# A change to a kernel

A Trainium2 kernel in Tile. Each change is traced through the code before it is run; then its result is given, and at the end why.

## The inputs

From the reference program:

~~~python
D_MODEL = 1024
BATCH = 1
SEQ = 512
DEPTH = 1
N_MIXERS = 2
N_META = 16
FOX_HEADS = 16
FOX_HEAD_DIM = D_MODEL // FOX_HEADS
FOX_Q_BLOCK = 128
HGRN_EXPAND = 128
HGRN_HEADS = D_MODEL // HGRN_EXPAND
HGRN_DK = HGRN_EXPAND
HGRN_DV = D_MODEL // HGRN_HEADS
HGRN_CHUNK = 64
FFN_HIDDEN = -(-8 * D_MODEL // (3 * 256)) * 256
N_FOX = (DEPTH + N_MIXERS - 1) // N_MIXERS
N_HGRN = DEPTH // N_MIXERS
EPS = 1e-6
CHUNK = 64
D_CONV = D_MODEL
CONV_K = 31
SSM_EXPAND = 2
D_INNER = SSM_EXPAND * D_MODEL
SSM_HEADDIM = 64
SSM_HEADS = D_INNER // SSM_HEADDIM
SSM_GROUPS = 4
SSM_HPG = SSM_HEADS // SSM_GROUPS
SSM_STATE = 128
SSM_CONV_K = 4
N_BRANCHES = 2
IN_GLU = 2 * D_CONV
IN_Z = D_INNER
IN_XBC = D_INNER + 2 * SSM_GROUPS * SSM_STATE
IN_DT = SSM_HEADS
IN_GATE = N_BRANCHES * D_MODEL
D_IN_PROJ = IN_GLU + IN_Z + IN_XBC + IN_DT + IN_GATE
MOE_GROUPS = 8
MOE_EXPERTS_PER_GROUP = 8
N_EXPERTS = MOE_GROUPS * MOE_EXPERTS_PER_GROUP
MOE_TOP_K = 2
D_FF_EXPERT = D_MODEL // 2
def setup_inputs(seed=0):
    out = dict(first_inputs(seed))
    for name, value in second_inputs(seed + 1).items():
        if name != "x":
            out[name + "_2"] = value
    return out
def setup_inputs(seed=0):
    import zlib
    import numpy as np
    out = dict(_drawn_inputs(seed))
    spreads = {}
    factors = {'attn_norm': 6.557,
     'ffn_norm': 3.544,
     'fox_q_norm': 8.0,
     'fox_k_norm': 8.0,
     'b_ada_2': 2.958,
     'norm1_g_2': 7.913,
     'cv_dw_b_2': 8.0,
     'cv_ln_g_2': 8.0,
     'cv_ln_b_2': 8.0,
     'ssm_conv_b_2': 8.0,
     'd_skip_2': 168.803,
     'ssm_norm_g_2': 8.0,
     'norm2_g_2': 6.317,
     'b_grp_2': 8.0,
     'b_er_2': 8.0,
     'final_g_2': 23.86}
    for name, (base, spread) in spreads.items():
        noise = np.random.default_rng([zlib.crc32(name.encode()), seed]).standard_normal(out[name].shape)
        drawn = base * np.exp(spread * noise) if base else spread * noise
        out[name] = jnp.asarray(drawn.astype(out[name].dtype))
    for name, factor in factors.items():
        out[name] = (out[name] * factor).astype(out[name].dtype)
    return out
~~~

## The kernel

This version passes the check below. Parts that the changes do not touch are left out, as marked.

~~~python
import itertools
from contextlib import ExitStack
import concourse.bass as bass
import concourse.tile as tile
from concourse import mybir
from concourse._compat import with_exitstack
F32 = mybir.dt.float32
F32R = mybir.dt.float32r
I32 = mybir.dt.int32
U32 = mybir.dt.uint32
AF = mybir.ActivationFunctionType
OP = mybir.AluOpType
# ... lines 13 to 23 left out
class Stream:
    def __init__(self, K, raw, parts, look):
        self.K, self.raw_n, self.parts_n, self.look = K, raw, parts, look
# ... lines 27 to 71 left out
    def fill(self, splits=9):
        i = self.n_get
        while self.n_dma < min(i + self.raw_n, len(self.src)):
            self._dma(self.n_dma)
            self.n_dma += 1
        while self.n_split < min(i + self.look + 1, len(self.src), splits + self.n_get):
            list(self._steps(self.n_split, 1))
            self.n_split += 1
    def get(self, fill=True):
# ... lines 81 to 84 left out
        self.raw.pop(i - 1, None)
        h, l = self.parts.pop(i)
        return h, l, self.raw[i]
class Kern:
# ... lines 89 to 92 left out
        self.ps = p("ps", space=PSUM)
# ... lines 94 to 102 left out
    def bank(self, tag, shape=(128, 512), bufs=None):
        n = {"A": 4, "B": 2, "C": 1, "E": 1}[tag]
        return self.ps.tile(list(shape), F32, name="ps" + tag, tag=tag, bufs=n)
# ... lines 106 to 142 left out
    def flush(self):
        while self.pend:
# ... lines 145 to 159 left out
    def form_b(self, x, nk, nfb, evac, raw_hook=None, halves=False):
# ... lines 161 to 164 left out
        for fb, ts_ in parts:
            acc = {t: self.bank("A") for t in ts_}
# ... lines 167 to 179 left out
    def form_a(self, x, nk, n256, evac, n_last=None):
        xh, xl = x
        for fb in range(n256):
            acc = [self.bank("A") for _ in range(2)]
# ... lines 184 to 252 left out
    def consts(self):
# ... lines 254 to 259 left out
        nc.gpsimd.affine_select(self.ident, self.ones[:, 0:128], pattern=[[-1, 128]], compare_op=OP.is_equal,
                                fill=0.0, base=0, channel_multiplier=1)
# ... lines 262 to 268 left out
        nc.gpsimd.affine_select(m, self.ones[:, 0:128], pattern=[[-1, 128]], compare_op=OP.is_ge,
                                fill=0.0, base=0, channel_multiplier=1)
        nc.vector.tensor_scalar(self.maskr, m, 1.0, -NEG, op0=OP.subtract, op1=OP.mult)
        nc.gpsimd.affine_select(self.tri, self.ones, pattern=[[1, 512]], compare_op=OP.is_ge,
                                fill=0.0, base=0, channel_multiplier=-1)
FILLS = [(s[0], int(s[1])) for s in "v0 g0 v1 g1 v2 g2 g3 v3 g4 g5 g6 g7".split()]
COUNTS = "214421131401113131122243120021003000"
def first_block(K, a, mod):
# ... lines 277 to 305 left out
    b = K.bank("B", (128, KD))
# ... lines 307 to 341 left out
    def meta_norm():
# ... lines 343 to 347 left out
        def fin():
            b = K.bank("B", (128, KD, NM))
# ... lines 350 to 373 left out
    def qk_evac(fb, t, acc):
# ... lines 375 to 378 left out
        def fin():
            qn = got[0]
            b = K.bank("B", (128, 4, 128))
# ... lines 382 to 390 left out
    def raw_hook(fb, kb, raw):
# ... lines 392 to 400 left out
        if kb == 3:
            s4 = K.t2([128, 512])
            nc.scalar.copy(s4, pm)
            def fin():
                b = K.bank("B", (NM, 512))
                nc.tensor.matmul(b, K.gsum, s4, start=True, stop=True)
                kn = qk_norm(b, NM)()
                def fin2():
                    b2 = K.bank("B", (128, 4, NM))
# ... lines 410 to 429 left out
    def logits(w):
        lf = K.t4([16, L])
        pf = K.narrow((w[:, 0:4], w[:, 4:8]), x, 16, K.t2)
        pfm = K.bank("B", (NM, NM))
# ... lines 434 to 447 left out
    def csum1(lf, lft):
        b = K.bank("B", (128, NT + 1, 16))
# ... lines 450 to 454 left out
    def csum2(lft, cT):
# ... lines 456 to 459 left out
        bm = K.bank("B", (16, NM))
# ... lines 461 to 467 left out
    def csum3(cT):
        b = K.bank("B", (128, NT, 16))
# ... lines 470 to 483 left out
    def value(q):
        ms = slice(q * 256, (q + 1) * 256)
        ws = []
        pm = K.bank("B", (128, 256))
# ... lines 488 to 494 left out
        for t in range(NT):
# ... lines 496 to 498 left out
            for kb, (h, l, _) in enumerate(ws):
# ... lines 500 to 505 left out
                if t == 0 and kb:
                    b = K.bank("B", (NM, 256))
# ... lines 508 to 544 left out
    def scores(u):
# ... lines 546 to 548 left out
        sc = [K.bank("A") for _ in range(2)]
        off = 0 if big else NM
        ka, kl = kp[m], kb[m % 2]
        qa = qp.pop(u)
# ... lines 553 to 568 left out
    def soft(u):
        m, i = units[u]
        w = 128 * (i + 1)
        sc = st.pop(u)
# ... lines 573 to 597 left out
    def norm(u):
        m, i = units[u]
        w = 128 * (i + 1)
        P, rs, rm = st.pop(u)
# ... lines 602 to 607 left out
    def ptrans(u):
        m, i = units[u]
        P = st.pop(u)
# ... lines 611 to 613 left out
        for g in range(0, len(blks), 4):
# ... lines 615 to 617 left out
            b = K.bank("B", (128, 4, 128))
# ... lines 619 to 631 left out
    def pv(u):
        m, i = units[u]
        pt, ptm = st.pop(u)
# ... lines 635 to 653 left out
    def put_o():
        m = whole.pop(0)
# ... lines 656 to 660 left out
    def need(*f):
        while len(fills) > sum(nf[FILLS.index(f) + 1:]):
            next(fills.pop(0))
# ... lines 664 to 674 left out
    while K.pend:
        if len(fills) > sum(nf[1:]):
            next(fills.pop(0))
        K.tick()
    for u in range(nu + 4):
# ... lines 680 to 694 left out
        for _ in range(min(int(COUNTS[u]), len(fills))):
            next(fills.pop(0))
# ... lines 697 to 701 left out
    while whole:
        put_o()
    while fills:
        next(fills.pop(0))
# ... lines 706 to 710 left out
    K.form_b(K.X, KD, 2, norm_evac(K, gain), halves=True)
    K.flush()
def norm_evac(K, gain):
# ... lines 714 to 716 left out
    def evac(fb, t, acc):
# ... lines 718 to 727 left out
        if fb == 1 and t % 2:
            rr = K.tiny([128, 2])
            def scale():
# ... lines 731 to 734 left out
                two.extend((n[t - 1 + e], K.diag(rr[:, e:e + 1]), t - 1 + e) for e in range(2))
# ... lines 736 to 745 left out
def ffn(K, a, mix):
# ... lines 747 to 749 left out
    for half, n in ((0, 6), (1, 5)):
        g = {}
        def evac(m, acc):
# ... lines 753 to 757 left out
            else:
                j = 2 * q + e - 2
                y = K.t2([128, S])
                nc.vector.tensor_tensor(y, g.pop(j), acc, op=OP.mult)
                K.split(hh[:, j], hl[:, j], y)
        if half == 0 and mix:
            mods, credit = mod_steps(K, a), [0.0]
            def tick():
                credit[0] += MOD_RATE
                while credit[0] >= 1:
# ... lines 768 to 787 left out
    K.scb = K.con.tile([128, KD], F32, name="scb")
    K.mod = K.dr.tile([6 * D], F32, name="mod")
# ... lines 790 to 797 left out
        nc.vector.tensor_scalar(K.scb, th, 0.5, None, op0=OP.mult)
    K.later(20, fin)
def mod_steps(K, a):
# ... lines 801 to 823 left out
    for r in range(3):
        acc = [K.tp.tile([128, D], F32, name="row", tag="row", bufs=K.nrow) for _ in range(2)]
        for k in range(KD):
            for i in range(2):
                load()
                c, w = K.scb[:, k:k + 1], raws.pop(0)
# ... lines 830 to 834 left out
        K.later(3, lambda r=r, acc=acc: sums(r, acc))
# ... lines 836 to 838 left out
def mixer_consts(K, a):
# ... lines 840 to 851 left out
    K.cols = c.tile([128, 64], F32, name="cols")
    K.cw31 = c.tile([128, 8, 31], F32, name="cw31")
    K.cw4 = c.tile([128, 24, 4], F32, name="cw4")
    n2 = K.const.tile([128, 24], F32, name="n2c")
    K.A2, K.B2 = n2[:, 0:8], n2[:, 8:16]
    def turn():
        b = K.bank("B", (128, 64))
        nc.tensor.transpose(b, st, K.ident[0:64, 0:64])
        nc.scalar.copy(K.cols, b)
        b = K.bank("B", (128, 4, 6))
# ... lines 862 to 866 left out
        b = K.bank("B", (128, 8, 43))
# ... lines 868 to 873 left out
    K.dsk = c.tile([128, 16], F32, name="dsk")
# ... lines 875 to 877 left out
    K.dtb = c.tile([32, 1], F32, name="dtb")
    nc.gpsimd.dma_start(K.dtb, a["dt_bias_2"][0].rearrange("(p o) -> p o", o=1))
    K.alog = c.tile([128, 32], F32, name="alog")
    nc.gpsimd.dma_start(K.alog, a["a_log_2"][0].rearrange("(o n) -> o n", o=1).to_broadcast([128, 32]))
def mixer_in(K, a):
# ... lines 883 to 893 left out
    B1.append(K.big.tile([4, 4, 128], F32R, name="four"))
# ... lines 895 to 897 left out
    def part(fb, t, acc):
# ... lines 899 to 913 left out
        def scale():
# ... lines 915 to 924 left out
            two.extend((qa[t - 1 + e], K.diag(p[:, e:e + 1]), t - 1 + e) for e in range(2))
# ... lines 926 to 944 left out
def mixer(K, a):
# ... lines 946 to 958 left out
    def tick_bg():
        for i in range(2):
            credit[i] += rate[i]
            while credit[i] >= 1:
                credit[i] -= 1
                if bg[i] and next(bg[i][0], 0) == 0:
                    bg[i].pop(0)
    K.on_tick = tick_bg
# ... lines 967 to 999 left out
    def dt1():
        b = K.bank("B", (128, NT, 32))
# ... lines 1002 to 1006 left out
    def dt2():
        b = K.bank("B", (128, NT, 32))
        mm(b, K.tri[:, 0:128], ad, start=True, stop=True)
        s_.activation(nacs, b, AF.Copy, scale=-1.0)
        b = K.bank("B", (128, NT, 32))
# ... lines 1012 to 1051 left out
    def evac_u(q, e, acc):
# ... lines 1053 to 1060 left out
        v_.scalar_tensor_tensor(pad[:, 30:], th, 1.0, hold.pop(m), op0=OP.add, op1=OP.mult)
# ... lines 1062 to 1097 left out
    def ssd(g):
        d = gr[g]
        while not all(i in d for i in range(6)):
# ... lines 1101 to 1113 left out
        b = K.bank("B", (128, 4, 128))
# ... lines 1115 to 1118 left out
        b = K.bank("B", (128, 3, 128))
# ... lines 1120 to 1126 left out
        def xtr(c):
            b = K.bank("B", (128, 8, 64))
# ... lines 1129 to 1151 left out
        def seg(m):
            for e in range(2):
                r = 2 * m + e
                b = K.bank("B", (128, 4, 128))
# ... lines 1156 to 1169 left out
        def out(m):
# ... lines 1171 to 1175 left out
            Wt.pop(2 * m), Wt.pop(2 * m + 1)
# ... lines 1177 to 1179 left out
            E = Eb.pop(m)
# ... lines 1181 to 1208 left out
        while ("z", 0) not in d:
# ... lines 1210 to 1215 left out
        while ("z", 1) not in d:
# ... lines 1217 to 1221 left out
        while ("z", 2) not in d:
# ... lines 1223 to 1225 left out
        while ("z", 3) not in d:
# ... lines 1227 to 1269 left out
        def f():
            also()
            next(gen, None)
        K.on_tick = f
# ... lines 1274 to 1276 left out
    def tick_ssd():
        tick_bg()
        if not cur and ready:
            cur.append(ready.pop(0))
        credit[2] += rate[2]
        while credit[2] >= 1:
            credit[2] -= 1
            if cur and next(cur[0], 0) == 0:
                cur.pop()
    def finish(g):
        while isinstance(gr[g], dict):
            K.tick()
    K.on_tick = tick_ssd
# ... lines 1290 to 1294 left out
    def ln():
        while bg[0] or bg[1]:
# ... lines 1297 to 1333 left out
        while gr:
# ... lines 1335 to 1341 left out
    for kind, g in MIX:
# ... lines 1343 to 1353 left out
        else:
            finish(g)
            K.form_a(lists(gr.pop(g)), 4, 4, evac_w(g))
# ... lines 1357 to 1361 left out
    while bg[0] or bg[1]:
# ... lines 1363 to 1365 left out
    K.on_tick = None
# ... lines 1367 to 1372 left out
    K.form_a((K.Cols([u[0] for u in uu]), K.Cols([u[1] for u in uu])), KD, 4, evac_cv)
# ... lines 1374 to 1377 left out
NOV = 32
UNITS = (2, 4, 2, 4, 2, 4, 2, 4, 2, 4, 2, 4, 2, 4, 2, 4, 4, 4, 4, 4)
NU = len(UNITS)
# ... lines 1381 to 1385 left out
def small(K, shape, dt=F32):
    return K.rk.tile(list(shape), dt, name="sm", tag="sm", bufs=18)
def interleaved(x, n):
    return x.rearrange("p (h c k) -> p h k c", h=2, k=n)
def moe_consts(K, a):
# ... lines 1391 to 1398 left out
    K.cb = P("cb", (128, 72))
    p_.dma_start(K.cb[:, 0:8], a["b_grp_2"][0].rearrange("(o n) -> o n", o=1).to_broadcast([128, 8]))
    p_.dma_start(K.cb[:, 8:72], a["b_er_2"][0].rearrange("(o n) -> o n", o=1).to_broadcast([128, 64]))
    K.G2 = P("G2", (128, D))
    p_.dma_start(K.G2, K.mod[5 * D:6 * D].rearrange("(o n) -> o n", o=1).to_broadcast([128, D]))
    K.iof = P("iof", (128, 128))
    p_.iota(K.iof, pattern=[[1, 128]], base=0, channel_multiplier=0, allow_small_or_imprecise_dtypes=True)
    K.ioc = P("ioc", (128, 1))
    p_.iota(K.ioc, pattern=[[0, 1]], base=0, channel_multiplier=1, allow_small_or_imprecise_dtypes=True)
    K.trs = P("trs", (128, 128), F32R)
    p_.tensor_tensor(K.trs, K.tri[:, 0:128], K.ident, op=OP.subtract)
    K.onr = P("onr", (128, 128), F32R)
# ... lines 1411 to 1418 left out
        v_.tensor_tensor(K.cb, K.cb, b, op=OP.add)
# ... lines 1420 to 1422 left out
    K.wr = wr
    K.lg = P("lg", (128, NT, 72))
    K.tot = P("tot", (128, NT, NE), F32R)
    nt = lambda name: P(name, (128, NT))
    K.gm, K.m1, K.m2 = [P(name, (128, NT, 8)) for name in ("gm", "m1", "m2")]
    K.el = P("el", (128, NT, 8))
    K.wt = [nt("wt0"), nt("wt1")]
    K.o0 = rk.tile([128, NT, 128], F32, name="o0", tag="o0", bufs=1)
    K.Z = rk.tile([128, KD, S], F32, name="z")
    K.gb = []
    K.keys, K.okeys, K.places = [P(name, (128, NT, 2)) for name in ("keys", "okeys", "places")]
    K.key, K.okey, K.place = [[x[:, :, n] for n in range(2)] for x in (K.keys, K.okeys, K.places)]
    K.eid = P("eid", (128, NT, 2))
    K.rks = P("rks", (128, NT, 2))
    K.comb = P("comb", (NE, 1))
    K.offc = P("offc", (NE, 1))
    p_.tensor_scalar(K.offc, K.ioc[0:NE], FIRST, AHEAD, op0=OP.is_lt, op1=OP.mult)
    p_.tensor_tensor(K.offc, K.offc, K.ioc[0:NE], op=OP.subtract)
def mix_out(K, a):
# ... lines 1442 to 1448 left out
    def turn(t, fb):
        b = K.bank("B", (128, 4, 128))
# ... lines 1451 to 1515 left out
    K.form_b(K.X, KD, 2, evac, lambda *_: K.R and K.R.fill(ahead.pop(0)), halves=True)
# ... lines 1517 to 1574 left out
def ranks(K):
# ... lines 1576 to 1585 left out
    for n in (2, 4):
        us = [u for u in range(NU) if UNITS[u] == n]
        while us:
            d = us[1] - us[0] if len(us) > 1 else 1
            m = 1
            while m < len(us) and us[m] - us[m - 1] == d:
                m += 1
            nc.gpsimd.iota(first[:, RANK[us[0]]:RANK[us[0]] + m * n].rearrange("p (m n) -> p m n", n=n),
                           pattern=[[128 * d, m], [128 // n, n]], base=128 * us[0] + 4096 * (n == 2),
# ... lines 1595 to 1606 left out
    v_.tensor_reduce(K.comb, first, axis=AX.X, op=OP.add)
# ... lines 1608 to 1611 left out
    K.lst = K.cb[:, 0:NE].bitcast(I32)
    v_.tensor_copy(K.lst, b[:, 0])
# ... lines 1614 to 1629 left out
def first_gather(K, ts):
    mm = K.nc.tensor.matmul
    for k in range(KD):
        new = k == 4 * len(K.gb)
        if new:
            K.gb.append(K.bank("A", (128, 4, 128)))
# ... lines 1636 to 1640 left out
def places(K, o, rel, ts, tile=None):
# ... lines 1642 to 1658 left out
    v_.tensor_tensor(ex, K.el, bc(K.m1), op=OP.subtract)
# ... lines 1660 to 1671 left out
    v_.tensor_tensor(K.wt[0], es, dn, op=OP.mult)
    v_.tensor_tensor(K.wt[1], x2, dn, op=OP.mult)
class Ring:
    def __init__(self, K, a):
        self.K, self.a = K, a
        self.order = [(u, w, h, i) for u, n in enumerate(UNITS) for w in ("w1_2", "w3_2", "w2_2") for h in range(2)
                      for i in range(n)]
        self.reg = {}
        self.slots = []
# ... lines 1681 to 1687 left out
        pool, bufs = self.slots[n % len(self.slots)]
        return pool.tile(shape, F32, name="we", tag="we", bufs=bufs)
    def matrix(self, u, w, i):
# ... lines 1691 to 1693 left out
        if (u, i) not in self.reg:
            r = RANK[u] + i
            self.reg[u, i] = self.K.nc.sync.value_load(self.K.lst[0:1, r:r + 1], min_val=0, max_val=NE - 1)
        return a[0, bass.ds(self.reg[u, i], 1)].rearrange("o r f -> (o r) f")
    def fill(self, now=99):
        end = min(self.n + now, len(self.order))
        while self.n < end and self.n < self.used + len(self.slots):
# ... lines 1701 to 1708 left out
            if u < NU - 1 or w != "w2_2" or h == 0:
# ... lines 1710 to 1719 left out
    def get(self, u, w, h):
        return [self.t.pop((u, w, h, i)) for i in range(UNITS[u])]
# ... lines 1722 to 1724 left out
def moe(K, a, out, mp):
# ... lines 1726 to 1728 left out
    K.tp = mp
    K.n2 = 3
    iof, ioc, wt, key, okey, place, tot = K.iof, K.ioc, K.wt, K.key, K.okey, K.place, K.tot
    A2, B2, G2 = K.A2, K.B2, K.G2
    T = lambda name, shape, dt=F32, n=1: mp.tile(list(shape), dt, name=name, tag=name, bufs=n)
    R = K.R
    def relative(keys, base):
        rel = []
        for n in range(2):
            r = small(K, (128, NT))
            if isinstance(base, float):
                v_.tensor_scalar(r, keys[n], -base, None, op0=OP.add)
            else:
                v_.tensor_scalar(r, keys[n], base, None, op0=OP.subtract)
            rel.append(r)
        return rel
    owb = lambda shape: T("owb", shape, F32, 2)
    def weighted(rel):
        ow = T("ow", (128, NT, 128))
        io = iof
        for t in range(NT):
            b = owb((128, 128))
            v_.tensor_scalar(ow[:, t], io, rel[0][:, t:t + 1], wt[0][:, t:t + 1], op0=OP.is_equal, op1=OP.mult)
            v_.tensor_scalar(b, io, rel[1][:, t:t + 1], wt[1][:, t:t + 1], op0=OP.is_equal, op1=OP.mult)
            p_.tensor_tensor(ow[:, t], ow[:, t], b, op=OP.add)
        return ow
    def chosen(rel):
        o = K.rk.tile([128, NT, 128], F32, name="o0", tag="o0", bufs=1)
        places(K, o, rel, range(NT), owb)
        return o
    def gather(x, o, k):
        b = K.bank("B", (128, 128))
        for t in range(NT):
            mm(b, K.Z[:, k, t * 128:(t + 1) * 128], o[:, t], start=t == 0, stop=t == NT - 1)
        into(x, b, k)
    def into(x, b, k, act=False):
        if act or k % 2:
            s_.activation(x[:, k], b, AF.Identity, scale=A2[:, k:k + 1], bias=B2[:, k:k + 1])
        else:
            v_.tensor_scalar(x[:, k], b, A2[:, k:k + 1], B2[:, k:k + 1], op0=OP.mult, op1=OP.add)
    def slots_T(ow):
        b = K.bank("B", (128, NT, 128))
        for t in range(NT):
            nc.tensor.transpose(b[:, t], ow[:, t], K.ident)
        oT = T("oT", (128, NT, 128), F32R, 2)
        w = T("wsl", (128, 1), F32, 4)
        v_.tensor_scalar(oT, b, 0.0, None, op0=OP.is_gt)
        v_.tensor_reduce(w, b.rearrange("p t n -> p (t n)"), axis=AX.X, op=OP.add)
        return oT, w
    def gated(b1, b3):
        g = K.t2([128, FE])
        s_.activation(g, b1, AF.Silu)
        v_.tensor_tensor(g, g, b3, op=OP.mult)
        return g
    def turn(g, hT):
        b = K.bank("B", (128, 4, 128))
        for i in range(4):
            nc.tensor.transpose(b[:, i], interleaved(g, 2)[:, i // 2, i % 2], K.ident)
        s_.copy(hT, b)
        return hT
    def weighed(b, wsl, f):
        y = K.t2([128, 512])
        v_.scalar_tensor_tensor(y, b, wsl, G2[:, f * 512:(f + 1) * 512], op0=OP.mult, op1=OP.mult)
        return y
    def scaled(b, wsl, f):
        y = weighed(b, wsl, f)
        yh, yl = T("yh", (128, 512), F32R, 2), T("yl", (128, 512), F32R, 2)
        K.split(yh, yl, y)
        return yh, yl
    def add_back(oT, y, t, f, bank=None):
        b = K.bank(bank or "CE"[f])
        for j in range(len(y)):
            mm(b, oT[:, t], y[j], start=j == 0, stop=j == len(y) - 1)
        r = res[:, t, f * 512:(f + 1) * 512]
        v_.tensor_tensor(r, r, b, op=OP.add)
    def unit(u, x, sl, back, fills, early):
        ne = UNITS[u]
        rows = [slice(128 // ne * e, 128 // ne * (e + 1)) for e in range(ne)]
        def step(q, n):
            for _ in range(n):
                if q:
                    q.pop(0)()
        hs = []
        for name in ("w1_2", "w3_2"):
            b = K.bank("A")
            for h in range(2):
                w = R.get(u, name, h)
                for k in range(4):
                    for e, r in enumerate(rows):
                        mm(b[r], x[:, 4 * h + k, r], w[e][:, k], start=h == 0 and k == 0,
                           stop=h == 1 and k == 3)
                R.done(u)
                for f in back[0:1] and back.pop(0):
# ... lines 1822 to 1827 stand in the diff
        step(fills, 1)
        bs = [K.bank("A") for _ in range(2)]
        def third(w, h, f):
            for k in range(2):
                for e, r in enumerate(rows):
                    mm(bs[f][r], hT[:, 2 * h + k, r], w[e][:, k, f * 512:(f + 1) * 512],
                       start=h == 0 and k == 0, stop=h == 1 and k == 1)
        if u == NU - 1:
            w = R.get(u, "w2_2", 0)
            for f in range(2):
                third(w, 0, f)
            step(fills, len(fills))
            oT, wsl = sl[0]
            fin = final()
            next(fin)
            w = R.get(u, "w2_2", 1)
            third(w, 1, 0)
            y = scaled(bs[0], wsl, 0)
            fin.send(lambda t: add_back(oT, y, t, 0, "CEBB"[t]))
            third(w, 1, 1)
            y1 = weighed(bs[1], wsl, 1)
            fin.send(lambda t: add_back(oT, y, t, 0, "CEBB"[t]))
            fin.send(lambda t: add_back(oT.bitcast(F32), (y1,), t, 1, "CEBB"[t]))
            return
        for h in range(2):
            w = R.get(u, "w2_2", h)
            for f in range(2):
                third(w, h, f)
            R.done(u)
            if h == 0:
                step(fills, 1)
        oT, wsl = sl[0]
        step(fills, len(fills))
        ys = [scaled(bs[f], wsl, f) for f in range(2)]
        return [[lambda t=t, f=f: add_back(oT, ys[f], t, f) for f in range(2)] for t in range(NT)]
    def overflow_list():
        b = K.bank("C", (128, NE))
        for t in range(NT):
            mm(b, K.onr, tot[:, t], start=t == 0, stop=t == NT - 1)
        cr = K.lg[:, 1, 0:NE]
        s_.copy(cr, b)
        yield
        b = K.bank("C", (NE, 128))
        nc.tensor.transpose(b, cr, K.ident)
        nov = K.tiny([NE, 1])
        cc, cap = K.tiny([NE, 1]), K.tiny([NE, 1])
        v_.tensor_scalar(cap, K.comb, 4096.0, None, op0=OP.is_ge)
        v_.tensor_scalar(cap, cap, 32.0, 32.0, op0=OP.mult, op1=OP.add)
        v_.tensor_tensor(cc, b[:, 0:1], cap, op=OP.subtract)
        for j in range(4):
            q = nov if j == 0 else K.tiny([NE, 1])
            v_.tensor_scalar(q, cc, float(128 * j), None, op0=OP.is_gt)
            if j:
                v_.tensor_tensor(nov, nov, q, op=OP.add)
        yield
        b = K.bank("C", (NE, 1))
        mm(b, K.trs[0:NE, 0:NE].bitcast(F32), nov, start=True, stop=True)
        ce, cx = K.tiny([NE, 1]), K.tiny([NE, 1])
        s_.copy(cx, b)
        v_.tensor_tensor(ce, cx, nov, op=OP.add)
        vals = K.lg[0:NE, 0, 0:2 * NOV + 1]
        ind = K.t2([NE, NOV])
        io = iof[0:NE, 0:NOV]
        v_.tensor_scalar(ind, io, cx, None, op0=OP.is_ge)
        v_.scalar_tensor_tensor(ind, io, ce, ind, op0=OP.is_lt, op1=OP.mult)
        v_.tensor_scalar(vals[:, 0:NOV], ind, ioc[0:NE], None, op0=OP.mult)
        bs = vals[:, NOV:2 * NOV]
        v_.tensor_scalar(bs, io, cx, 128.0, op0=OP.subtract, op1=OP.mult)
        of = K.tiny([NE, 1])
        v_.scalar_tensor_tensor(of, ioc[0:NE], 1024.0, cap, op0=OP.mult, op1=OP.add)
        v_.scalar_tensor_tensor(bs, bs, of, ind, op0=OP.add, op1=OP.mult)
        v_.tensor_copy(vals[:, 2 * NOV:], nov)
        yield
        b = K.bank("C", (128, 2 * NOV + 1))
        mm(b, K.onr[0:NE].bitcast(F32), vals, start=True, stop=True)
        base, lst = K.lg[:, 2, 0:NOV], K.lg[:, 3, 0:NOV].bitcast(I32)
        cnt = T("cnt", (128, 1), I32)
# ... lines 1905 to 1914 stand in the diff
                n = 2 if w == "w2_2" else 4
                t = K.t2([128, 512])
                src = a[w][0, bass.ds(e, 1)].rearrange("o (h p k) f -> h k (o p) f", h=2, k=n)
                nc.sync.dma_start(t, src[r // n, r % n, :, f * 512:(f + 1) * 512])
                return t
            rel = relative(okey, base[:, bass.ds(i, 1)])
            o = chosen(rel)
            x = T("xe", (128, KD, 128), F32, 2)
            for k in range(KD):
                gather(x, o, k)
            oT, wsl = slots_T(weighted(rel))
            hs = []
            for name in ("w1_2", "w3_2"):
                b = K.bank("A")
                for k in range(KD):
                    mm(b, x[:, k], load(name, k, 0), start=k == 0, stop=k == KD - 1)
                hs.append(b)
# ... lines 1932 to 1945 stand in the diff
        s_.activation(K.tiny([128, 1]), K.eps, AF.Sqrt)
        two = [R.spare() for _ in range(2)]
        ys = [two[t // 2][:, t % 2] for t in range(NT)]
        ss = K.tiny([128, 2, NT])
        r = K.tiny([128, NT])
        fs = [slice(0, 512), slice(512, D)]
        for t in range(NT):
            if t % 2 == 0:
                add = yield
            add(t)
            x, y = res[:, t, fs[0]], ys[t][:, fs[0]]
            s_.activation(y, x, AF.Square, accum_out=ss[:, 0, t:t + 1])
            p_.tensor_tensor(y, x, fg[:, fs[0]], op=OP.mult)
            p_.tensor_scalar(ss[:, 0, t:t + 1], ss[:, 0, t:t + 1], 1.0 / D, EPS, op0=OP.mult, op1=OP.add)
        add = yield
        for t in range(NT + 1):
            if t < NT:
                add(t)
                s_.activation(ys[t][:, fs[1]], res[:, t, fs[1]], AF.Square, accum_out=ss[:, 1, t:t + 1])
                q = r[:, t:t + 1]
                s_.activation(q, ss[:, 1, t:t + 1], AF.Sqrt, bias=ss[:, 0, t:t + 1], scale=1.0 / D)
            if t:
                y, q = ys[t - 1], r[:, t - 1:t]
                v_.reciprocal(q, q)
                s_.activation(y[:, fs[0]], y[:, fs[0]], AF.Copy, scale=q)
                v_.scalar_tensor_tensor(y[:, fs[1]], res[:, t - 1, fs[1]], q, fg[:, fs[1]], op0=OP.mult, op1=OP.mult)
                nc.sync.dma_start(out[0, (t - 1) * 128:t * 128], y)
        yield
    def prepare(u):
        x = T("xe", (128, KD, 128), F32, 2)
        m, sl = [], []
        def start():
            m.append(relative(place, 128.0 * u))
            m.append(chosen(m[0]))
        def step(k):
            gather(x, m[1], k)
            if k == 3:
                m.append(weighted(m[0]))
        def turn():
            sl.append(slots_T(m.pop()))
        return [start] + [lambda k=k: step(k) for k in range(KD)] + [turn], x, sl
    R.fill(12 * FIXED - R.n)
    x, sl, ow = T("xe", (128, KD, 128), F32, 2), [], []
    rest = enumerate(first_gather(K, range(2, NT)))
    def first():
        i, b = next(rest)
        for e in range(4):
            into(x0, b[:, e], 4 * i + e, i == 0)
    def slots():
        weights(K)
        ow.append(weighted(key))
    def turn0():
        sl0.append(slots_T(ow.pop()))
    x0, sl0 = x, sl
    first()
    next(K.order)
    R.fill()
    ovl = []
# ... lines 2004 to 2015 stand in the diff
        early, fills = steps[:1], steps[1:]
        more = []
        if u == 0:
            fills[2:2] = [turn0]
            more, fills[5:9] = fills[5:9], []
        elif u < 5:
            fills.append(lambda: next(ov, 0))
        back = unit(u, x, sl, back, fills, early)
        if more:
            back[0][0:0] = more
        x, sl = nx, nsl
@with_exitstack
def fused_kernel(ctx: ExitStack, tc: tile.TileContext, a, out, dbg=None, stage=9):
    nc = tc.nc
    ctx.enter_context(tc.manual_schedule())
    K = Kern(ctx, tc)
    K.consts()
    W = K.W = Stream(K, 4, 3, 2)
    w = a["fox_w_in"][0]
    W.add_b(w[:, 0:2 * D], 4, 0, KD)
    for kind, m in FILLS:
        if kind == "v":
            W.add_a(w, 2 * D + m * 256, 1, KD)
        else:
            W.add_c(w, 3 * D + m * 128, 1)
    W.add_b(a["fox_w_out"][0], 2, 0, KD, True)
    wi, wo = a["ffn_w_in"][0], a["ffn_w_out"][0]
    for j0, n in ((0, 6), (6, 5)):
        for j in range(j0, j0 + n):
            W.add_a(wi, j * 256, 1, KD)
            W.add_a(wi, FH + j * 256, 1, KD)
        W.add_b(wo, 2, 2 * j0, 2 * n, j0 > 0)
    if stage > 2:
        wi = a["w_in_2"][0]
        def add_u(j):
            W.add_a(wi, j * 256, 1, KD)
            W.add_a(wi, D + j * 256, 1, KD)
        def add_p(g):
            W.add_a(wi, 4096 + g * 512, 2, KD)
            W.add_bc(wi[:, 6144 + g * 128:6272 + g * 128], wi[:, 6656 + g * 128:6784 + g * 128], KD)
        for kind, g in MIX:
            if kind == "u":
                add_u(g)
            elif kind == "p":
                add_p(g)
            elif kind == "z":
                W.add_a(wi, 2048 + g * 512, 2, KD)
            elif kind == "c":
                W.add_a(wi, 7200, 4, KD)
            else:
                W.add_a(a["w_ssm_out_2"][0][g * 512:(g + 1) * 512], 0, 4, 4)
        W.add_a(wi, 7200 + D, 4, KD)
        W.add_a(a["w_cv_out_2"][0], 0, 4, KD)
        W.add_b(a["w_mix_out_2"][0], 2, 0, KD, True)
    K.n4, K.n2, K.nrow = 3, 3, 1
    with tc.tile_pool(name="big", bufs=1) as K.big:
        K.tp = K.big
        first_block(K, a, stage > 2)
    def dump():
        for t in range(NT):
            nc.sync.dma_start(out[0, t * 128:(t + 1) * 128], K.res[:, t])
    K.resp = ctx.enter_context(tc.tile_pool(name="resp", bufs=1, side="right"))
    K.res = K.resp.tile([128, NT, D], F32, name="res")
    with tc.tile_pool(name="big2", bufs=1) as K.big:
        K.tp = K.big
        K.n4, K.n2, K.nrow = 8, 5, 3
        fox_out(K, a)
        if stage == 1:
            return dump()
        ffn(K, a, stage > 2)
        if stage == 2:
            return dump()
    with tc.tile_pool(name="big3", bufs=1) as K.big:
        K.ng = 38
        K.taps = {'u': (1.5, 1.5, 1), 'p': (0.1, 0.8, 1), 'z': (2, 1.25, 1), 'w': (1.5, 1, 0.5), 'c': (2.5, 0.25, 1)}
        mixer(K, a)
    right = lambda name: ctx.enter_context(tc.tile_pool(name=name, bufs=1, side="right", reuse_waits="tile"))
    K.rk = right("rk")
    K.R = None
    if stage > 3:
        K.R = Ring(K, a)
        K.R.add(right("ring"), 6, 0)
    with tc.tile_pool(name="big4", bufs=1, reuse_waits="tile") as K.big:
        K.tp = K.big
        K.n4, K.n2, K.nrow = 2, 4, 1
# ... lines 2101 to 2111 left out
_INS = [
# ... lines 2113 to 2116 left out
    'w1_2', 'w3_2', 'w2_2', 'final_g_2',
# ... lines 2118 to 2139 left out
~~~

## The check

Each version is built for the chip and then run in the instruction-level simulator with its race detector on. The run must end, and the outputs must be finite and agree with the reference within bounds. A version can fail by a data race, a semaphore race, a deadlock, NaN or inf, wrong values, a read of memory that it has not written, or a refusal by the build. The simulator fills memory that was never written with NaN and refuses most reads of bytes that still belong to an earlier tile. Tile gives a tile its slot at its first write; tiles of one tag take their slots in the order in which the code first writes them, while other ready work may be reordered; a deadlock over slots is found when the kernel is built.

## Change 1, to the kernel above

~~~diff
--- before.py
+++ after.py
@@ -1822,6 +1822,11 @@
                     f()
             step(early, 1)
             hs.append(b)
+            if u == NU - 1 and name == "w1_2":
+                while back:
+                    for f in back.pop(0):
+                        f()
+                overflow(*ovl)
         g = gated(*hs)
         step(fills, 1)
         hT = turn(g, K.t2([128, 4, 128]))
@@ -1905,10 +1910,9 @@
         v_.tensor_copy(base, b[:, NOV:2 * NOV])
         v_.tensor_copy(lst, b[:, 0:NOV])
         v_.tensor_copy(cnt, b[:, 2 * NOV:])
-        ovl.extend((base, lst, cnt))
-        yield
-    def overflow(base, lst, cnt):
-        n_ov = nc.values_load(cnt[0:1, 0:1], min_val=0, max_val=NOV)
+        ovl.extend((base, lst, nc.values_load(cnt[0:1, 0:1], min_val=0, max_val=NOV)))
+        yield
+    def overflow(base, lst, n_ov):
         with tc.If(n_ov > 0), tc.For_i(0, n_ov, 1) as i:
             e = nc.sync.value_load(lst[0:1, bass.ds(i, 1)], min_val=0, max_val=NE - 1)
             def load(w, r, f):
@@ -1932,14 +1936,14 @@
             hT = turn(gated(*hs), T("ow", (128, 4, 128)))
             bs = []
             for f in range(2):
-                b = K.bank("A")
+                b = K.bank("CE"[f])
                 for k in range(4):
                     mm(b, hT[:, k], load("w2_2", k, f), start=k == 0, stop=k == 3)
                 bs.append(b)
             for f in range(2):
                 y = scaled(bs[f], wsl, f)
                 for t in range(NT):
-                    add_back(oT, y, t, f)
+                    add_back(oT, y, t, f, "B")
     def final():
         fg = R.spare()[:, 0]
         p_.dma_start(fg, a["final_g_2"].rearrange("(o n) -> o n", o=1).to_broadcast([128, D]))
@@ -2004,12 +2008,6 @@
     ov = overflow_list()
     back = [[first], [slots]]
     for u in range(NU):
-        if u == NU - 1:
-            for q in back:
-                for f in q:
-                    f()
-            back = []
-            overflow(*ovl)
         steps, nx, nsl = [], None, None
         if u + 1 < NU:
             steps, nx, nsl = prepare(u + 1)
~~~

### Trace

1. The diff, hunk by hunk.
 - Hunk 1, `unit`: for `u == NU - 1` after the `w1_2` bank is appended, drains `back` (banks C, E, tiles `res`, `yh`, `yl`, `oT`) and calls `overflow(*ovl)`.
 - Hunk 2, `overflow_list`: `nc.values_load(cnt[0:1, 0:1], ...)` moves here; `ovl` holds base, lst and the register value. `overflow` takes `n_ov`.
 - Hunk 3, `overflow`: the two `w2_2` banks change from tag A to C and E; `add_back` gets bank "B".
 - Hunk 4, main loop: the drain and the call before unit 19 go.

2. Names and order. `unit` now uses `ovl` and `overflow` as closures over `moe`. `overflow` is defined before the loop runs and `ovl = []` precedes it. Is `ovl` filled by then? `elif u < 5: fills.append(lambda: next(ov, 0))` runs at u = 1, 2, 3, 4. The generator has yields after `s_.copy(cr, b)`, after the `nov` loop, after `tensor_copy(vals[:, 2 * NOV:], nov)`, and after `ovl.extend`. The fourth `next`, at u = 4, reaches the extend, since `step(fills, len(fills))` empties the list. Three entries match three parameters, so the call is well formed.

3. The register load. `v_.tensor_copy(cnt, b[:, 2 * NOV:])` writes `cnt` just before `values_load` reads it, so Tile sees a plain read after write. Can the early load block a producer? Its inputs are a PE matmul into bank C and three Vector copies, all earlier in the code. Every weight that those engines need in order to get there was requested by a fill that the code calls before the load. Nothing waits on a later instruction. The value is then kept from u = 4 to u = 19; the Ring keeps sync registers in the same manner in `self.reg[u, i]`, and nothing printed rewrites the count. The stall costs time only.

4. The list data over the longer wait. `base` is `K.lg[:, 2, 0:NOV]` and `lst` is `K.lg[:, 3, 0:NOV]`. They were already read at u = 19, and after u = 4 no printed line writes `K.lg`. The loop's `value_load(lst[0:1, bass.ds(i, 1)])` stays where it was.

5. The `back` list at u = 19. Unit 18 returns NT = 4 entries of two adds. The `w1_2` loop has h = 0 and 1, each with `back[0:1] and back.pop(0)`, so t = 0 and 1 run. The new `while back` runs t = 2 and 3. For `w3_2`, `back[0:1]` is an empty list, which is falsy, and the `for` iterates over nothing. No add is lost or repeated: 8 adds in total. `early` and `fills` are both empty for unit 19, because `steps = []`, so no prepare step falls inside.

6. PSUM tag A, 4 slots. Unit 18 finished its two `bs` banks in `scaled` before it returned. Unit 19 takes A for `w1_2` (held until `gated`). The loop takes two A banks for `hs`, released by the loop's `gated`. After the loop `w3_2` takes one. Largest count: 3 held in the loop, then 2, then 2 more for `bs` after `g = gated(*hs)` has read the two. With the former A banks for `w2_2` the count would still have needed the loop's pair to be released first; with C and E that need disappears. No slot cycle on A.

7. Tags C and E, 1 slot each. Does anything hold them during the loop? The drained adds of step 5 are the last users, and each ends with `v_.tensor_tensor(r, r, b, op=OP.add)`. In the loop, `bs[0]` is C and `bs[1]` is E, both live until `scaled`. If `add_back` had stayed on C, the f = 0 adds could have taken C after `scaled(bs[0])`, but E at f = 1 likewise; the code uses "B" instead. `b = K.bank(bank or "CE"[f])` gives B, 2 slots. At that point `gather`, `slots_T` and `turn` banks have been read. For t = 0 to 3 and f = 0, 1 the eight B tiles take turns, each read by Vector before reuse. Shapes are the default (128, 512), one bank of 2 KiB. After the loop, `final` uses "CEBB", free again.

8. Does the open `w1_2` result suffer from the loop's matmuls? The PSUM page of the Trainium skill says that `first_mm` clears written-bits over the one bank that holds the output, and data is untouched. The `w1_2` group has already stopped at h = 1, k = 3, and the loop's groups sit in other tiles, which take whole banks. Its bits and data survive.

9. SBUF tiles that must outlive the loop. `x` of unit 19 is still needed by `w3_2`. Tag `xe` has 2 slots: one for it, the other, of unit 18, last read by unit 18's `w3_2` matmuls. The loop's `x` takes that one. `sl[0]` holds one `oT` of 2; unit 18's `oT` is freed by the drain before the loop, and the loop takes it. `wsl` has 4. `yh` and `yl` have 2 each; unit 18's pairs are last read by the drained adds, so draining first is what frees them. `ow` (1 slot) was consumed by `slots_T` in unit 18's last fill; in the loop `weighted`'s `ow` is read by `slots_T` before `hT` takes the slot. `o0` (1 slot) was read by unit 18's gathers. `K.t2`: `g` of unit 19 is made after the loop, so none is held; the loop's load tiles, `g` and `y` follow as they did.

10. Ring weights. `R.done(u)` for h = 0, 1 comes before the branch, so refills concern slots whose matmuls stand before it. The bodies of `done` and part of `fill` are left out. `w3_2` tiles may be in flight while the loop runs; `R.get` fetches them afterwards, and their matmuls wait for the loads. `R.spare()` in `final` still follows every use above. Could the loop's sync DMAs sit behind a fill that waits for a matmul past the branch? `self.n < self.used + len(self.slots)` admits only slots already counted as used, so not on the printed lines.

11. `res` updates. Drained adds, loop adds and the final adds are all Vector read-modify-writes on the same `res` tile in code order; `final` starts after `fills` are done at `next(fin)`. The sums differ only in where they sit, not in terms.

12. Operands. `add_back` in the loop uses `oT` F32R with F32R `y`; C and E banks are read by `scaled` on Vector, which may read PSUM. Each `weighed` has one PSUM input and SBUF `G2`. All legal.

13. Weighing. The riskiest new access is the `w1_2` bank kept open across a runtime loop that takes two A slots; four slots and the finished accumulation of steps 6 and 8 close it. The early drain closes `yh`, `yl` and `oT`. The remaining doubt is the unprinted Ring code and the long-held register. The forecast is that the version passes.

Verdict before the run: it passes the check (chance of passing: 82 in 100).

### Result

The version passed the check. It also gave the right result on a Trainium2 chip.

## Why change 1 passed

A near version deadlocked:

~~~text
DeadlockException: Deadlock detected!
Tile psA_18793 (needed by I-18679, BassTileConditionalBlock from kernel.py::1916) is waiting for a slot of tag 'A' of pool 'ps' (bufs=4); only 1 of that tag's slots is held (by psA_18594), but this control-flow block can't start until as many are free as its body uses.
If the tiles on a line above must be live at the same time, raise bufs= for their tag or give some of them another tag.
  line 2134, in kernel: with _tile.TileContext(nc) as tc:
~~~

From that version to this one:

~~~diff
--- before.py
+++ after.py
@@ -1937,5 +1937,5 @@
             bs = []
             for f in range(2):
-                b = K.bank("A")
+                b = K.bank("CE"[f])
                 for k in range(4):
                     mm(b, hT[:, k], load("w2_2", k, f), start=k == 0, stop=k == 3)
@@ -1944,5 +1944,5 @@
                 y = scaled(bs[f], wsl, f)
                 for t in range(NT):
-                    add_back(oT, y, t, f)
+                    add_back(oT, y, t, f, "B")
     def final():
         fg = R.spare()[:, 0]
~~~

The sensitive place is tag "A", with 4 slots. Change 1 calls `overflow(*ovl)` after `hs.append(b)` for `w1_2`, so that unit's bank is still held for `g = gated(*hs)` when the `tc.If` block must start. The rule comes from the near version's message: a control-flow block "can't start until as many are free as its body uses".

In the near version the body used "A" for the two `hs` banks and, through `b = K.bank("A")`, for the two `w2_2` banks: four. One slot was held by psA_18594, by the code likely the `w1_2` bank, so three were free. Its release needs `gated`, which comes after the block: a cycle.

`b = K.bank("CE"[f])` cuts the body's use of "A" to two, against three free. C and E have one slot each, and the drain `while back` finishes unit 18's adds in them before the block. `add_back(oT, y, t, f, "B")` sends the sums to "B", of which unit 19 holds none there. Whether the "CE" line alone, with the adds left on C and E, would also build is not run.

The trace in hindsight. The forecast was right, but its slot argument missed the deciding rule. Step 6 located tag "A" and the held `w1_2` bank. Its words "would still have needed the loop's pair to be released first" are false: by the message, four slots must be free before the block starts, and three were, so a release inside the body comes too late. Step 13's "four slots" does not suffice as the closure; three free against two used does. Steps 5, 7 and 9 check that the drain frees E, C, `yh`, `yl` and `oT`, which holds. Steps 3 and 10 rested partly on left-out Ring lines; the pass, in the simulator and on the chip, settles the early register load and the Ring doubt for this run.

To carry over. When a runtime `tc.If` body is moved to a point where an earlier tile is still live past it, count per tag the slots that the whole body uses against those free at entry, not just the overlap of lifetimes inside it.
